# A change to a kernel

A Trainium2 kernel in raw Bass. Each change is traced through the code before it is run; then its result is given, and at the end why.

## The inputs

From the reference program:

~~~python
D_MODEL = 1024
BATCH = 1
SEQ = 256
DEPTH = 4
GRID_W = 64
CTX_LEN = 256
N_MIXERS = 3
N_CONV_LAYERS = (DEPTH + 2) // 3
N_SSM_LAYERS = (DEPTH + 1) // 3
N_ATTN_LAYERS = DEPTH // 3
DEEPNORM_ALPHA = (2 * DEPTH) ** 0.25
DEEPNORM_BETA = (8 * DEPTH) ** -0.25
LN_EPS = 1e-5
RMS_EPS = 1e-6
CONV_WIDTH = 31
SSM_D_INNER = 2 * D_MODEL
SSM_HEAD_DIM = 64
SSM_HEADS = SSM_D_INNER // SSM_HEAD_DIM
SSM_GROUPS = 8
SSM_HPG = SSM_HEADS // SSM_GROUPS
SSM_STATE = 128
SSM_CONV_WIDTH = 5
SSM_CHUNK = 128
SSM_BC = SSM_GROUPS * SSM_STATE
SSM_XBC = SSM_D_INNER + 2 * SSM_BC
SSM_IN = SSM_D_INNER + SSM_XBC + 2 * SSM_HEADS
ATTN_HEAD_DIM = 64
ATTN_HEADS = D_MODEL // ATTN_HEAD_DIM
ATTN_KV_HEADS = 4
ATTN_Q_PER_KV = ATTN_HEADS // ATTN_KV_HEADS
ATTN_QKV = (ATTN_HEADS + 2 * ATTN_KV_HEADS) * ATTN_HEAD_DIM
ATTN_BLOCK = 128
ROPE_THETA = 10000.0
FFN_HIDDEN = -(-8 * D_MODEL // (3 * 256)) * 256
F32 = jnp.float32
kernel_name = "hybrid_conv_ssd_gqa_diffusion_trunk"
~~~

The reference program's inputs, by name, type and shape:

~~~text
x: float32 [1, 256, 1024]
c: float32 [1, 1024]
ctx: float32 [1, 256, 1024]
c_ctx: float32 [1024]
ada_w: float32 [4, 1024, 6144]
ada_b: float32 [4, 6144]
ln_mix_g: float32 [4, 1024]
ln_mix_b: float32 [4, 1024]
ln_ffn_g: float32 [4, 1024]
ln_ffn_b: float32 [4, 1024]
ffn_w1: float32 [4, 1024, 2816]
ffn_w3: float32 [4, 1024, 2816]
ffn_w2: float32 [4, 2816, 1024]
conv_pw1_w: float32 [2, 1024, 2048]
conv_pw1_b: float32 [2, 2048]
conv_dw_w: float32 [2, 31, 1024]
conv_dw_b: float32 [2, 1024]
conv_norm_g: float32 [2, 1024]
conv_norm_b: float32 [2, 1024]
conv_pw2_w: float32 [2, 1024, 1024]
conv_pw2_b: float32 [2, 1024]
ssm_in_w: float32 [1, 1024, 6208]
ssm_conv_w: float32 [1, 5, 4096]
ssm_conv_b: float32 [1, 4096]
ssm_a_log: float32 [1, 64]
ssm_dt_bias: float32 [1, 64]
ssm_d: float32 [1, 32]
ssm_norm_g: float32 [1, 2048]
ssm_out_w: float32 [1, 2048, 1024]
attn_qkv_w: float32 [1, 1024, 1536]
attn_q_norm: float32 [1, 64]
attn_k_norm: float32 [1, 64]
attn_out_w: float32 [1, 1024, 1024]
~~~

## The kernel

This version passes the check below. Parts that the changes do not touch are left out, as marked.

~~~python
from contextlib import ExitStack
import numpy as np
import concourse.bass as bass
from concourse import mybir
F32 = mybir.dt.float32
F32R = mybir.dt.float32r
ALU = mybir.AluOpType
ACT = mybir.ActivationFunctionType
P = 128
D = 1024
KT = D // P
SEG = 256
N = 2 * SEG
DEPTH = 4
MIX, FFN = 0, 1
ALPHA = (2 * DEPTH) ** 0.25
# ... lines 17 to 21 left out
HT = FH // P
FG = HT // 2
DI = 2 * D
GROUPS = 8
HPG = 4
HD = 64
CW = 5
XW = SEG + CW - 1
CH = 128
NC = N // CH
PE_TAPS = {0: 9, 3: 11}
CONV_LAYERS, SSM_LAYER, ATTN_LAYER = (0, 3), 1, 2
# ... lines 34 to 37 left out
FFN_UNITS = 4 * FG + 2 * FG
def mix_base(L):
    return sum(MIXER_UNITS[i] + FFN_UNITS for i in range(L))
def ffn_base(L):
    return mix_base(L) + MIXER_UNITS[L]
UNITS = ffn_base(DEPTH - 1) + FFN_UNITS
NORMS = [("conv", 0), (MIX, 0), (FFN, 0), (MIX, 1), (FFN, 1), (MIX, 2), (FFN, 2), ("conv", 3), (MIX, 3), (FFN, 3)]
OPERANDS = [((MIX, 0), 8), (("conv", 0), 8), ((FFN, 0), 8), ((MIX, 1), 8), (("ssm", 1), 16), ((FFN, 1), 8), ((MIX, 2), 8),
            (("attn", 2), 8), ((FFN, 2), 8), ((MIX, 3), 8), (("conv", 3), 8), ((FFN, 3), 8)]
X_BASE = {key: sum(n for _, n in OPERANDS[:i]) for i, (key, _) in enumerate(OPERANDS)}
# ... lines 48 to 59 left out
PAR, NPAR = params()
CST = {"ident": 0, "mask_f": 128, "mask_b": 256, "rot": 384, "headmean": 512, "cos": 640, "sin": 896, "sel": 1152}
NCST = 1154
def program(nc, xT, condT, par_d, cst_d, adaw, wstream, out_d, layers=DEPTH):
    root = ExitStack()
    with root:
        def sb(name, shape, dt=F32, scope=root):
            return scope.enter_context(nc.sbuf_tensor(name, shape, dt))
        def sem(name):
            return root.enter_context(nc.semaphore(name))
        h = sb("h", [P, KT, N])
        xh = sb("xh", [P, KT, N], F32R)
        xl = sb("xl", [P, KT, N], F32R)
# ... lines 73 to 76 left out
        cst = sb("cst_sb", [P, NCST])
        condraw = sb("condraw", [P, KT, 2])
# ... lines 79 to 85 stand in the diff
        adarow = rs
        credit = sb("credit", [P, 4])
        bank = [root.enter_context(nc.psum_tensor(f"bank{i}", [P, N], F32)) for i in range(8)]
# ... lines 89 to 92 left out
        with ExitStack() as s:
# ... lines 94 to 97 left out
            cacc = sb("cacc", [P, 2, N], F32, s)
            cz = sb("cz", [P, KT * N], F32, s)
# ... lines 100 to 134 left out
        h_landed = sem("h_landed")
# ... lines 136 to 142 left out
        cond_ready = sem("cond_ready")
        x_ready = sem("x_ready")
# ... lines 145 to 156 stand in the diff
        pair_done = {L: sem(f"pair_done{L}") for L in range(layers)}
        gate_done = {L: sem(f"gate_done{L}") for L in range(layers)}
        hid_ready = {L: sem(f"hid_ready{L}") for L in range(layers)}
        cpair_free = {L: sem(f"cpair_free{L}") for L in CONV_LAYERS}
        diag_ready = {L: sem(f"diag_ready{L}") for L in CONV_LAYERS}
        taps_done = {L: sem(f"taps_done{L}") for L in CONV_LAYERS}
        cpair_done = {L: sem(f"cpair_done{L}") for L in CONV_LAYERS}
        cgate_done = {L: sem(f"cgate_done{L}") for L in CONV_LAYERS}
# ... lines 165 to 218 left out
        def segs(L):
            return (0, 1) if L < ATTN_LAYER else (1,)
        def first(L):
            return segs(L)[0] * SEG
        def tok(L):
            return slice(first(L), N)
        WIDE = ffn_base(ATTN_LAYER)
        def ring(n):
            return 2 if n < WIDE else 4
# ... lines 228 to 233 left out
        def col(name, k, width=1):
            at = PAR[name][0]
            return par[:, at + k:at + k + width]
        def modc(L, m, k, c):
            at = (m * KT + k) * 2 + c
            return mod[:, L % 2, at:at + 1]
        def half(a):
            return a.rearrange("p (s t) -> p s t", s=2)
        def lname(which):
            return ("mix", "ffn")[which]
# ... lines 244 to 246 left out
        def _(sp):
            sp.dma_start(par[:, :], par_d).then_inc(par_landed, 16)
            sp.dma_start(condraw[:, :, :], condT).then_inc(par_landed, 16)
            sp.dma_start(cst[:, :], cst_d).then_inc(par_landed, 16)
            sp.dma_start(h[:, :, :], xT).then_inc(h_landed, 16)
            def load(n, slot, split=None):
                if split is not None:
                    sp.wait_ge(split_ready, split)
                sp.dma_start(raw[:, slot, :], wstream[n, :, :]).then_inc(raw_landed[slot], 16)
# ... lines 256 to 258 left out
            with sp.Fori(1, whole // 4) as i:
                for slot in range(4):
                    load(i * 4 + slot, slot, i * 4 + (slot - 3))
# ... lines 262 to 268 stand in the diff
                    sp.dma_start(out_d[:, k, :], h[:, k, :]).then_inc(out_landed, 16)
            sp.wait_ge(out_landed, 16 * KT)
        @block.gpsimd
        def _(pool):
            pool.memset(credit[:, 0:1], 0.0).then_inc(split_free, 2)
            def low_part(base, g=0):
                hi, lo = split_slot(base)
                pool.wait_ge(hi_ready, g * 4 + base + 1)
                pool.tensor_tensor(lo, raw[:, base % 4, :], hi.bitcast(F32), ALU.subtract).then_inc(split_ready, 1)
# ... lines 278 to 286 left out
        def _(act):
# ... lines 288 to 291 left out
            def ada_row_out(c, b):
                act.wait_ge(ada_used, c * 2 + 2)
                act.activation(adarow[:, :], bank[b][:, :], ACT.Copy).then_inc(ada_row, 1)
            def high_part(base, g=0, stride=4):
                hi, _ = split_slot(base)
# ... lines 297 to 300 left out
                act.activation(hi, raw[:, base % 4, :], ACT.Copy).then_inc(hi_ready, 1)
            def high_parts(a, b):
                b = min(b, used)
                for a, b in ((a, min(b, WIDE)), (max(a, WIDE), b)):
                    if b - a >= 8:
                        with act.Fori(0, (b - a) // 4) as i:
                            for c in range(4):
                                high_part(a + c, i)
# ... lines 309 to 344 stand in the diff
                with act.Fori(0, 4) as g:
                    for c in range(3):
                        high_part(mix_base(L) + ring(mix_base(L)) + c, g)
                    for p in range(2):
# ... lines 349 to 353 left out
                        act.activation(act_tmp[:, p, tok(L)], bank[2 * p + 1][:, tok(L)], ACT.Sigmoid,
                                       bias=par[:, bass.ds(g * 2 + (PAR[f"pw1_b{j}"][0] + KT + p), 1)]
                                       ).then_inc(cgate_done[L], 1)
                    high_part(mix_base(L) + ring(mix_base(L)) + 3, g)
                    for p in range(2):
                        act.wait_ge(cpair_free[L], g * 2 + p + 3)
                        for i in range(PE_TAPS[L]):
                            w = par[:, bass.ds(g * (2 * (TAPS + 1)) + (p * (TAPS + 1) + PAR[f"dw{j}"][0] + i), 1)]
                            ins = act.activation(diag[:, p, i, :], cst[:, 0:P], ACT.Copy, scale=w)
                        ins.then_inc(diag_ready[L], 1)
                    if L == 0:
                        for i in range(2):
                            ada_row_out(g * 2 + (EARLY + i), 6)
# ... lines 367 to 384 stand in the diff
                if L + 1 < layers:
                    c0 = CHUNKS * (L + 1)
                    if L > 0:
                        act.wait_ge(x_ready, X_BASE[FFN, L] + 1)
                        load_ada(c0, 0, None)
                        load_ada(c0, 1, None)
                with act.Fori(0, FG) as g:
# ... lines 392 to 396 left out
                    high_part(ffn_base(L) + lead + 2, g)
                    for p in range(2):
                        if p == 0:
                            act.wait_ge(pair_done[L], g + 1)
                        else:
                            act.wait_ge(split_free, unit_done(ffn_base(L) + g * 4 + 3))
                        act.wait_ge(pair_free[L], g * 2 + p + 1)
# ... lines 404 to 410 stand in the diff
                if role < 2:
                    act.activation(zs[:, role, :], bank[role][:, :], ACT.Silu).then_inc(proj_read, 1)
                else:
                    r = role - 2
                    act.activation(xraw[:, r, :, 2:2 + SEG], half(bank[r % 2][:, :]), ACT.Copy).then_inc(proj_read, 1)
            def ssm_silu(g, par, r):
                act.wait_ge(conv_done, g * 4 + r + 1)
                act.activation(xc[:, par, r, :], tmp[:, r % 2, :], ACT.Silu).then_inc(xc_ready, 1)
            def ssm_group(it, gg):
                g = it * 2 + gg
                last = isinstance(it, int) and gg == 1
# ... lines 422 to 452 left out
            def ssm_mixer():
# ... lines 454 to 484 left out
                for g in range(GROUPS):
# ... lines 486 to 493 left out
                    act.activation(rs[:, :], bank[4 + g % 2][:, :], ACT.Ln, scale=4.0, bias=col("eps_rms", 0))
                    act.drain()
# ... lines 496 to 502 stand in the diff
                act.activation(credit[:, 3:4], col("one", 0), ACT.Copy).then_inc(qkv_free, 4)
                def copy_out(g, i, to):
                    for c in range(3):
                        high_part(b + 2 + c, g)
                    for t in range(4):
# ... lines 508 to 511 left out
                        dst, src = to(i, t)
                        act.activation(dst, src, ACT.Copy).then_inc(qkv_free, 1)
# ... lines 514 to 517 left out
                def head_scales(c0, src):
# ... lines 519 to 524 left out
                    for e in range(2):
                        act.activation(rsh[:, e, :], rsh[:, e, :], ACT.Exp, scale=-0.5).then_inc(hrs_ready, 1)
# ... lines 527 to 530 left out
                def numerators(t, s):
                    act.wait_ge(mx_ready, t + 1)
                    act.activation(prob[:, s % 4, :], bank[s % 4][:, :], ACT.Exp, scale=0.125,
                                   bias=asm_[:, s % 4, 1:2], accum_out=asm_[:, s % 4, 2:3]).then_inc(ex_ready, 1)
                def steps(it, last):
                    for s in range(8):
                        if not (last and s == 7):
                            numerators(it * 8 + s + 1, s + 1)
                        act.wait_ge(ptr_done, it * 8 + s + 1)
                        act.activation(pT[:, s % 2, :], bank[4 + s % 2][:, :], ACT.Copy).then_inc(pt_ready, 1)
                numerators(0, 0)
# ... lines 542 to 548 stand in the diff
                load_ada(0, slot, None)
            act.activation(cond[:, :, 0:2], condraw[:, :, :], ACT.Silu).then_inc(cond_ready, 1)
            with act.Fori(0, EARLY) as c:
                load_ada(c + 1, 0, c * 2 + 1)
# ... lines 553 to 572 stand in the diff
                whi, wlo = split_slot(like)
                pe.wait_ge(split_ready, n + 1)
                for t in range(4):
                    if before is not None:
                        before(t)
                    for kk in range(2):
                        w = slice((kk * 4 + t) * P, (kk * 4 + t + 1) * P)
                        hi, lo = xk[kk]
                        for i, (a, b) in enumerate(((whi, hi), (wlo, hi), (whi, lo))):
                            mm = pe.matmul(banks[t][:, cols], a[:, w], b, start=start and kk == 0 and i == 0,
                                           stop=last and kk == 1 and i == 2)
                    if t == 3:
                        mm.then_inc(split_free, 1)
                    elif last and tile_done and tile_done[t] is not None:
                        mm.then_inc(tile_done[t], 1)
            def x_tiles(cols, ku):
                return [(xh[:, 2 * ku + kk, cols], xl[:, 2 * ku + kk, cols]) for kk in range(2)]
            def out_product(n0, L, operand):
# ... lines 591 to 608 stand in the diff
                    pe.wait_ge(ada_landed[s], 16 * (c + 1))
                    for k in range(4):
                        mm = pe.matmul(bank[b][32 * k:32 * k + 32, :], cond[:, 4 * s + k, :], ada[:, s, k, :],
                                       start=s == 0, stop=s == 1)
                    mm.then_inc(ada_used, 1)
            def ada_columns(c, b=5, at=0):
                pe.wait_ge(ada_row, c + 1)
                for q in range(4):
                    mm = pe.matmul(bank[b][:, bass.ds(at + 2 * q, 2)], adarow[:, q * P:(q + 1) * P],
                                   cst[:, CST["sel"]:CST["sel"] + 2], start=True, stop=True)
                mm.then_inc(ada_col, 1)
            def conv_mixer(L):
# ... lines 621 to 629 left out
                def taps(g):
                    for p in range(2):
                        pe.wait_ge(diag_ready[L], g * 2 + p + 1)
                        for i in range(PE_TAPS[L]):
                            mm = pe.matmul(half(bank[4 + p][:, :])[:, segs(L)[0]:2, :], diag[:, p, i, :],
                                           vbuf[:, p, segs(L)[0]:2, i:i + SEG], start=i == 0, stop=i == PE_TAPS[L] - 1)
                        mm.then_inc(taps_done[L], 1)
# ... lines 637 to 646 left out
                with pe.Fori(0, 3) as g:
                    project(g + 1, lambda ku: late_modulation(g, ku))
# ... lines 649 to 658 stand in the diff
                    if t % 2 == 0:
                        pe.wait_ge(pair_free[L], g * 2 + t // 2 + 1)
                with pe.Fori(0, FG) as g:
                    for ku in range(4):
                        pe.wait_ge(x_ready, X_BASE[FFN, L] + 2 * ku + 2)
                        four_tiles(g * 4 + (ffn_base(L) + ku), ffn_base(L) + ku, x_tiles(tok(L), ku), bank[0:4], tok(L),
# ... lines 665 to 672 left out
                n0 = ffn_base(L) + 4 * FG
# ... lines 674 to 677 left out
                for s in range(2):
                    if s == 1 and L + 1 < layers:
                        pe.wait_ge(mod_ready, CHUNKS * (L + 2))
                    banks = bank[4 * s:4 * s + 4]
                    def unit(ku, j, start, last):
                        four_tiles(n0 + FG * s + ku, n0 + FG * s + j, [hid(ku * 2), hid(ku * 2 + 1)], banks, tok(L),
# ... lines 684 to 696 stand in the diff
                for k in range(KT):
                    w = slice(k * P, (k + 1) * P)
                    for i, (a, b) in enumerate(((wh, xh), (wl, xh), (wh, xl))):
                        mm = pe.matmul(to[:, :], a[:, slot, w], b[:, k, :], start=k == 0 and i == 0,
                                       stop=k == KT - 1 and i == 2)
                mm.then_inc(split_free, 1)
            ORDER = ((0, 1, 2, 3), (1, 0, 3, 2))
            def ssm_group(it, gg):
                g = it * 2 + gg
                last = isinstance(it, int) and gg == 1
                B, C, x0 = xc[:, gg, 0, :], xc[:, gg, 1, :], xc[:, gg, 2:4, :]
# ... lines 708 to 782 left out
            def ssm_mixer():
# ... lines 784 to 805 left out
                n0 = mix_base(SSM_LAYER) + 49
                def x16(k):
                    a, b = (xh, xl) if k < KT else (x2h, x2l)
                    return a[:, k % KT, :], b[:, k % KT, :]
                def group_square(g):
                    pe.wait_ge(gsq_ready, 2 * g + 2)
# ... lines 812 to 828 stand in the diff
                def group(g, cols):
                    def before(t):
                        pe.wait_ge(qkv_free, g * 4 + t + 1)
                    for ku in range(4):
                        pe.wait_ge(x_ready, X_BASE[MIX, L] + 2 * ku + 2)
# ... lines 834 to 839 left out
                for c in range(NC):
                    for t in range(2):
                        at = (c % 2) * 2 * P + t * P
                        mm = pe.transpose(bank[6 + c // 2][:, at:at + P], kv[:, t, c * CH:(c + 1) * CH], cst[:, 0:P])
# ... lines 844 to 865 left out
                def steps(it, last):
                    for s in range(9):
# ... lines 868 to 878 left out
                        if s:
# ... lines 880 to 884 left out
                            for c in range(NC):
                                mm = pe.matmul(bank[6 + a][64 * e:64 * e + 64, qt * CH:(qt + 1) * CH], vtok[:, c, v],
# ... lines 887 to 899 left out
            for L in range(layers):
                if L in CONV_LAYERS:
                    conv_mixer(L)
                elif L == SSM_LAYER:
# ... lines 904 to 912 stand in the diff
                dve.wait_ge(ada_used, c * 2 + 2)
                dve.tensor_copy(adarow[:, :], bank[4][:, :]).then_inc(ada_row, 1)
            def ada_to_mod(c, chunk, L):
                dve.wait_ge(ada_col, c + 1)
                dve.tensor_tensor(mod[:, L % 2, bass.ds(chunk * 8, 8)], bank[5][:, 0:8],
                                  par[:, bass.ds(chunk * 8 + (PAR["ada_b"][0] + 96 * L), 8)], ALU.add
                                  ).then_inc(mod_ready, 1)
            def finish_mod(L, scales=(1, 4)):
                dve.drain()
                for m in scales:
                    s = mod[:, L % 2, m * 16:m * 16 + 16]
                    dve.tensor_scalar(s, s, 1.0, None, ALU.add)
                if L in CONV_LAYERS and 4 in scales:
                    gate = mod[:, L % 2, 32:48].rearrange("p (k c) -> p k c", c=2)
                    b = col(f"pw2_b{CONV_LAYERS.index(L)}", 0, KT)
# ... lines 928 to 951 stand in the diff
                    else:
                        dve.wait_ge(split_free, unit_done(n_sweep[s]))
                    for c in segs(L):
# ... lines 955 to 990 stand in the diff
                        dve.wait_ge(taps_done[L], m + 1)
                        dve.scalar_tensor_tensor(
                            vbuf[:, p, lo:2, PAD:PAD + SEG], half(bank[2 * p][:, :])[:, lo:2, :],
                            par[:, bass.ds(m + PAR[f"pw1_b{j}"][0], 1)], half(act_tmp[:, p, :])[:, lo:2, :],
                            ALU.add, ALU.mult).then_inc(cpair_free[L], 1)
                        dve.tensor_copy(dwc[:, p, :],
                                        par[:, bass.ds(m * (TAPS + 1) + PAR[f"dw{j}"][0], TAPS + 1)])
                    dve.drain()
                    for tap in range(PE_TAPS[L], TAPS):
                        for p in range(2):
                            acc = half(cacc[:, p, :])[:, lo:2, :]
                            v = vbuf[:, p, lo:2, tap:tap + SEG]
                            w = dwc[:, p, tap:tap + 1]
                            if tap == PE_TAPS[L]:
                                dve.tensor_scalar(acc, v, w, dwc[:, p, TAPS:TAPS + 1], ALU.mult, ALU.add)
# ... lines 1006 to 1026 stand in the diff
                    dve.drain()
                    dve.tensor_tensor(xl[:, m, tok(L)], z(m), xh[:, m, tok(L)].bitcast(F32), ALU.subtract
                                      ).then_inc(x_ready, 1)
            def ffn(L):
                dve.memset(credit[:, 2:3], 0.0).then_inc(pair_free[L], 2)
                with dve.Fori(0, FG) as g:
# ... lines 1033 to 1072 left out
            ORDER = ((0, 1, 2, 3), (1, 0, 3, 2))
# ... lines 1074 to 1077 left out
                def wide(a, n):
                    shape = list(a.shape)
                    return a.unsqueeze(len(shape)).broadcast_to(shape + [n])
# ... lines 1081 to 1241 left out
            def attn_mixer():
# ... lines 1243 to 1306 left out
                probabilities(0, 0)
                with dve.Fori(0, 3) as it:
# ... lines 1309 to 1323 stand in the diff
                    sweeps = [mix_base(L) + 19, mix_base(L) + 23]
                elif L == SSM_LAYER:
                    ssm_mixer()
                    sweeps = [mix_base(L) + 56, mix_base(L) + 64]
# ... lines 1328 to 1339 stand in the diff
        w = np.concatenate([w, np.zeros((w.shape[0], P - w.shape[1] % P), w.dtype)], axis=1)
    return w.reshape(w.shape[0] // P, P, w.shape[1] // P, P).transpose(0, 2, 1, 3)
# ... lines 1342 to 1344 left out
def weight_units(i, layers=DEPTH):
# ... lines 1346 to 1354 left out
    def sweeps(t, kn):
# ... lines 1356 to 1358 left out
    for L in range(layers):
        if L in CONV_LAYERS:
# ... lines 1361 to 1397 left out
    for L in range(DEPTH):
# ... lines 1399 to 1409 left out
    conv = np.concatenate([np.asarray(i["ssm_conv_w"][0]), np.asarray(i["ssm_conv_b"])])
# ... lines 1411 to 1439 left out
def laid_out(i, layers=DEPTH):
# ... lines 1441 to 1461 left out
~~~

## The check

Each version is built for the chip and then run in the instruction-level simulator with its race detector on. The run must end, and the outputs must be finite and agree with the reference within bounds. A version can fail by a data race, a semaphore race, a deadlock, NaN or inf, wrong values, a read of memory that it has not written, or a refusal by the build. The simulator fills memory that was never written with NaN and refuses most reads of bytes that still belong to an earlier tile.

## Change 1, to the kernel above

~~~diff
--- before.py
+++ after.py
@@ -79,7 +79,8 @@
         cond = sb("cond", [P, KT, 32])
         mod = sb("mod", [P, 2, 96])
         gbias = sb("gbias", [P, KT, 2])
-        meanm = sb("meanm", [P, P])
+        meanm = sb("meanm", [P, 2, P])
+        affine = sb("affine", [P, 56])
         tmp = sb("tmp", [P, 2, N])
         act_tmp = sb("act_tmp", [P, 2, N])
         rs = sb("rs", [P, N])
@@ -145,12 +146,15 @@
         ah_ready = sem("ah_ready")
         y_done = sem("y_done")
         z_ready = sem("z_ready")
-        mean_done = sem("mean_done")
-        zc_ready = sem("zc_ready")
+        shift_done = sem("shift_done")
+        d_ready = sem("d_ready")
         sq_ready = sem("sq_ready")
         sq_used = sem("sq_used")
+        delta_done = sem("delta_done")
+        var_ready = sem("var_ready")
         rstd_ready = sem("rstd_ready")
-        n_ready = sem("n_ready")
+        u_ready = sem("u_ready")
+        xf_ready = sem("xf_ready")
         h_ready = sem("h_ready")
         silu_ready = sem("silu_ready")
         pair_free = {L: sem(f"pair_free{L}") for L in range(layers)}
@@ -262,7 +266,7 @@
             for n in range(whole, used):
                 load(n, n % 4, n - 3)
             for k in range(KT):
-                sp.wait_ge(h_ready, KT * (2 * layers - 1) + k + 1)
+                sp.wait_ge(h_ready, k + 1)
                 if layers == DEPTH:
                     sp.dma_start(out_d[:, k, :], h[:, k, SEG:N]).then_inc(out_landed, 16)
                 else:
@@ -309,36 +313,60 @@
                         a += (b - a) // 4 * 4
                     for n in range(a, b):
                         high_part(n)
-            def residual(L, which):
-                biased = which == MIX and L in CONV_LAYERS
+            def first_residual():
                 for k in range(KT):
-                    act.wait_ge(x_ready, X_BASE[which, L] + k + 1)
-                    for c in segs(L):
+                    act.wait_ge(x_ready, k + 1)
+                    for c in range(2):
                         t = slice(c * SEG, (c + 1) * SEG)
-                        if biased:
-                            ins = act.activation(h[:, k, t], h[:, k, t], ACT.Identity, scale=ALPHA,
-                                                 bias=gbias[:, k, c:c + 1])
-                        else:
-                            ins = act.activation(h[:, k, t], h[:, k, t], ACT.Copy, scale=ALPHA)
+                        ins = act.activation(h[:, k, t], h[:, k, t], ACT.Identity, scale=ALPHA, bias=gbias[:, k, c:c + 1])
                     ins.then_inc(ah_ready, 1)
-            def norm_scale(kind, L, src):
+            def squares(kind, L, src, tiles):
                 li = NORMS.index((kind, L))
-                act.preload_act_table_set("natural_log_exp_and_others")
-                for m in range(KT):
-                    act.wait_ge(zc_ready, KT * li + m + 1)
+                for m in tiles:
+                    act.wait_ge(d_ready, KT * li + m + 1)
                     if m >= 2:
                         act.wait_ge(sq_used, KT * li + m - 1)
                     act.activation(act_tmp[:, m % 2, tok(L)], src(m), ACT.Square).then_inc(sq_ready, 1)
-                act.wait_ge(sq_used, KT * li + KT)
-                act.activation(rs[:, tok(L)], bank[1][:, tok(L)], ACT.Ln, bias=col("eps_ln", 0))
+            def inverse_deviation(kind, L):
+                act.wait_ge(var_ready, NORMS.index((kind, L)) + 1)
+                act.activation(rs[:, tok(L)], tmp[:, 1, tok(L)], ACT.Ln, bias=col("eps_ln", 0))
                 act.drain()
                 act.activation(rs[:, tok(L)], rs[:, tok(L)], ACT.Exp, scale=-0.5).then_inc(rstd_ready, 1)
-            def norm_bias(kind, L):
-                li = NORMS.index((kind, L))
-                for m in range(KT):
-                    act.wait_ge(n_ready, KT * li + m + 1)
-                    act.activation(h[:, m, tok(L)], h[:, m, tok(L)], ACT.Identity,
-                                   bias=col(f"ln_{lname(kind)}_b{L}", m)).then_inc(h_ready, 1)
+            def post_norm(L, which, a, end):
+                li = NORMS.index((which, L))
+                src = lambda m: h[:, m, tok(L)]
+                act.preload_act_table_set("natural_log_exp_and_others")
+                early = end if end <= WIDE else end + 2
+                high_parts(a, early)
+                squares(which, L, src, range(4))
+                high_parts(early, early + 1)
+                squares(which, L, src, range(4, KT))
+                inverse_deviation(which, L)
+                final = which == FFN and L == layers - 1
+                def next_residual(k):
+                    act.wait_ge(x_ready, x0 + k + 1)
+                    act.activation(h[:, k, tok(L)], h[:, k, tok(L)], ACT.Identity, scale=affine[:, 32 + k:33 + k],
+                                   bias=affine[:, 40 + k:41 + k]).then_inc(ah_ready, 1)
+                if final:
+                    for k in range(KT):
+                        act.wait_ge(u_ready, KT * li + k + 1)
+                        act.activation(src(k), src(k), ACT.Identity, scale=col(f"ln_ffn_g{L}", k),
+                                       bias=col(f"ln_ffn_b{L}", k)).then_inc(h_ready, 1)
+                    return
+                x0 = X_BASE[(FFN, L) if which == MIX else (MIX, L + 1)]
+                for k in range(KT):
+                    act.wait_ge(u_ready, KT * li + k + 1)
+                    for c in segs(L):
+                        t = slice(c * SEG, (c + 1) * SEG)
+                        ins = act.activation(act_tmp[:, k % 2, t], h[:, k, t], ACT.Identity,
+                                             scale=affine[:, 2 * k + c:2 * k + c + 1],
+                                             bias=affine[:, 16 + 2 * k + c:17 + 2 * k + c])
+                    ins.then_inc(xf_ready, 1)
+                    if k >= 1:
+                        next_residual(k - 1)
+                    if k == 2:
+                        high_parts(early + 1, end + ring(end))
+                next_residual(KT - 1)
             def conv_mixer(L):
                 j = CONV_LAYERS.index(L)
                 act.preload_act_table_set("sigmoid_and_others")
@@ -367,18 +395,23 @@
                             load_ada(g * 2 + (EARLY + i + 1), 0, g * 4 + (2 * (EARLY + i) + 1))
                             load_ada(g * 2 + (EARLY + i + 1), 1, g * 4 + (2 * (EARLY + i) + 2))
                 n = N - first(L)
-                norm_scale("conv", L, lambda m: cz[:, m * n:(m + 1) * n])
+                li = NORMS.index(("conv", L))
+                act.preload_act_table_set("natural_log_exp_and_others")
+                squares("conv", L, lambda m: cz[:, m * n:(m + 1) * n], range(KT))
+                inverse_deviation("conv", L)
                 act.preload_act_table_set("silu_and_others")
                 for m in range(KT):
-                    act.wait_ge(n_ready, KT * NORMS.index(("conv", L)) + m + 1)
+                    act.wait_ge(u_ready, KT * li + m + 1)
                     z = cz[:, m * n:(m + 1) * n]
-                    act.activation(z, z, ACT.Silu, bias=col(f"cn_b{j}", m)).then_inc(silu_ready, 1)
+                    act.activation(z, z, ACT.Silu, scale=col(f"cn_g{j}", m), bias=col(f"cn_b{j}", m)
+                                   ).then_inc(silu_ready, 1)
                 lead = mix_base(L) + 16 + ring(mix_base(L))
-                high_parts(lead, lead + 2)
                 if L == 0:
+                    high_parts(lead, lead + 2)
                     act.wait_ge(mod_done, 1)
-                residual(L, MIX)
-                high_parts(lead + 2, ffn_base(L) + ring(ffn_base(L)))
+                    first_residual()
+                    lead += 2
+                post_norm(L, MIX, lead, ffn_base(L))
             def ffn(L):
                 act.preload_act_table_set("silu_and_others")
                 lead = ring(ffn_base(L))
@@ -404,7 +437,7 @@
                         act.activation(act_tmp[:, p, tok(L)], bank[2 * p][:, tok(L)], ACT.Silu
                                        ).then_inc(gate_done[L], 1)
                     high_part(ffn_base(L) + lead + 3, g)
-                high_parts(ffn_base(L) + 4 * FG + lead, ffn_base(L) + FFN_UNITS + lead)
+                post_norm(L, FFN, ffn_base(L) + 4 * FG + lead, ffn_base(L) + FFN_UNITS)
             def ssm_project(q, role):
                 n = mix_base(SSM_LAYER) + q
                 act.wait_ge(split_free, unit_done(n))
@@ -496,7 +529,7 @@
                     act.activation(rs[:, :], rs[:, :], ACT.Exp, scale=-0.5).then_inc(grs_ready, 1)
                     if g:
                         high_part(b + 50 + g)
-                high_parts(b + 58, b + 67)
+                post_norm(SSM_LAYER, MIX, b + 58, b + 65)
             def attn_mixer():
                 b = mix_base(ATTN_LAYER)
                 act.preload_act_table_set("natural_log_exp_and_others")
@@ -542,7 +575,7 @@
                 with act.Fori(0, 3) as it:
                     steps(it, False)
                 steps(3, True)
-                high_parts(b + 14, ffn_base(ATTN_LAYER) + ring(ffn_base(ATTN_LAYER)))
+                post_norm(ATTN_LAYER, MIX, b + 14, WIDE)
             act.wait_ge(par_landed, 48)
             act.wait_ge(cleared, 1)
             for slot in range(2):
@@ -553,20 +586,13 @@
                 load_ada(c + 1, 1, c * 2 + 2)
             high_parts(0, 2)
             for L in range(layers):
-                if L not in CONV_LAYERS:
-                    residual(L, MIX)
                 if L in CONV_LAYERS:
                     conv_mixer(L)
                 elif L == SSM_LAYER:
                     ssm_mixer()
                 else:
                     attn_mixer()
-                norm_scale(MIX, L, lambda m: h[:, m, tok(L)])
-                norm_bias(MIX, L)
-                residual(L, FFN)
                 ffn(L)
-                norm_scale(FFN, L, lambda m: h[:, m, tok(L)])
-                norm_bias(FFN, L)
         @block.tensor
         def _(pe):
             def four_tiles(n, like, xk, banks, cols, start, last=False, tile_done=(), before=None):
@@ -591,18 +617,31 @@
                 for s in range(2):
                     for ku in range(4):
                         n = n0 + 4 * s + ku
+                        if s == 1 and ku == 3:
+                            moments(MIX, L, h_tiles(L), range(4))
                         pe.wait_ge(x_ready, X_BASE[operand, L] + (KT if operand == "attn" else 2 * ku + 2))
                         four_tiles(n, n, x_tiles(tok(L), ku), bank[4 * s:4 * s + 4], tok(L), ku == 0, ku == 3,
                                    [y_done] * 3)
-            def norm_sums(kind, L, src):
+                        if s == 1 and ku == 0:
+                            shift(MIX, L, h_tiles(L))
+                moments(MIX, L, h_tiles(L), range(4, KT))
+            def h_tiles(L):
+                return lambda m: h[:, m, tok(L)]
+            def shift(kind, L, src):
                 li = NORMS.index((kind, L))
-                for m in range(KT):
-                    pe.wait_ge(z_ready, KT * li + m + 1)
-                    mm = pe.matmul(bank[0][:, tok(L)], meanm[:, :], src(m), start=m == 0, stop=m == KT - 1)
-                mm.then_inc(mean_done, 1)
-                for m in range(KT):
+                for m in range(4):
+                    pe.wait_ge(z_ready, 4 * li + m + 1)
+                    mm = pe.matmul(bank[0][:, tok(L)], meanm[:, 1, :], src(m), start=m == 0, stop=m == 3)
+                mm.then_inc(shift_done, 1)
+            def moments(kind, L, src, tiles):
+                li = NORMS.index((kind, L))
+                for m in tiles:
+                    pe.wait_ge(d_ready, KT * li + m + 1)
+                    mm = pe.matmul(bank[1][:, tok(L)], meanm[:, 0, :], src(m), start=m == 0, stop=m == KT - 1)
+                    if m == KT - 1:
+                        mm.then_inc(delta_done, 1)
                     pe.wait_ge(sq_ready, KT * li + m + 1)
-                    pe.matmul(bank[1][:, tok(L)], meanm[:, :], act_tmp[:, m % 2, tok(L)], start=m == 0,
+                    pe.matmul(bank[2][:, tok(L)], meanm[:, 0, :], act_tmp[:, m % 2, tok(L)], start=m == 0,
                               stop=m == KT - 1).then_inc(sq_used, 1)
             def ada_rows(c, b=4):
                 for s in range(2):
@@ -649,10 +688,12 @@
                     taps(g)
                 for ku in range(3):
                     late_modulation(3, ku)
-                taps(3)
                 pe.wait_ge(cpair_free[L], 2 + KT)
                 n = N - first(L)
-                norm_sums("conv", L, lambda m: cz[:, m * n:(m + 1) * n])
+                z = lambda m: cz[:, m * n:(m + 1) * n]
+                shift("conv", L, z)
+                taps(3)
+                moments("conv", L, z, range(KT))
                 out_product(mix_base(L) + 16, L, "conv")
             def ffn(L):
                 def before(t):
@@ -684,13 +725,18 @@
                                    start, last, [y_done] * 3)
                     pe.wait_ge(hid_ready[L], HT - 2)
                     unit(0, 0, True, False)
+                    if s == 1:
+                        shift(FFN, L, h_tiles(L))
                     with pe.Fori(0, (FG - 3) // 4) as i:
                         for j in range(1, 5):
                             unit(i * 4 + j, j, False, False)
                     for j in range(1 + (FG - 3) // 4 * 4, FG - 1):
                         unit(j, j, False, False)
+                    if s == 1:
+                        moments(FFN, L, h_tiles(L), range(4))
                     pe.wait_ge(hid_ready[L], HT)
                     unit(FG - 1, FG - 1, False, True)
+                moments(FFN, L, h_tiles(L), range(4, KT))
             def one_tile(q, slot, to):
                 n = q + mix_base(SSM_LAYER)
                 pe.wait_ge(split_ready, n + 1)
@@ -812,17 +858,22 @@
                     if g >= 2:
                         pe.wait_ge(grs_ready, g - 1)
                     for e in range(2):
-                        mm = pe.matmul(bank[4 + g % 2][:, :], meanm[:, :], act_tmp[:, e, :], start=e == 0, stop=e == 1)
+                        mm = pe.matmul(bank[4 + g % 2][:, :], meanm[:, 0, :], act_tmp[:, e, :], start=e == 0, stop=e == 1)
                     mm.then_inc(gsq_used, 1)
                 group_square(0)
                 for s in range(2):
                     for ku in range(8):
                         if s == 0 and ku + 1 < GROUPS:
                             group_square(ku + 1)
+                        if s == 1 and ku == 7:
+                            moments(MIX, SSM_LAYER, h_tiles(SSM_LAYER), range(4))
                         pe.wait_ge(x_ready, X_BASE["ssm", SSM_LAYER] + 2 * ku + 2)
                         n = n0 + 8 * s + ku
                         four_tiles(n, n, [x16(2 * ku), x16(2 * ku + 1)], bank[4 * s:4 * s + 4], tok(SSM_LAYER), ku == 0,
                                    ku == 7, [y_done] * 3)
+                        if s == 1 and ku == 0:
+                            shift(MIX, SSM_LAYER, h_tiles(SSM_LAYER))
+                moments(MIX, SSM_LAYER, h_tiles(SSM_LAYER), range(4, KT))
             def attn_mixer():
                 L = ATTN_LAYER
                 b = mix_base(L)
@@ -904,9 +955,7 @@
                     ssm_mixer()
                 else:
                     attn_mixer()
-                norm_sums(MIX, L, lambda m: h[:, m, tok(L)])
                 ffn(L)
-                norm_sums(FFN, L, lambda m: h[:, m, tok(L)])
         @block.vector
         def _(dve):
             def ada_to_sbuf(c):
@@ -928,24 +977,55 @@
                     for c in range(2):
                         dve.tensor_tensor(gbias[:, :, c], gate[:, :, c], b, ALU.mult)
                 dve.drain()
-            def modulate(L, which, k):
-                if (which, L) == (MIX, 0):
-                    dve.wait_ge(h_landed, 16)
-                else:
-                    dve.wait_ge(h_ready, KT * (2 * L + which - 1) + k + 1)
-                both = (which, L) == (MIX, ATTN_LAYER)
-                for c in (0, 1) if both else segs(L):
+            def first_operand(k):
+                for c in range(2):
                     t = slice(c * SEG, (c + 1) * SEG)
-                    sc, sh = modc(L, 3 * which + 1, k, c), modc(L, 3 * which, k, c)
+                    sc, sh = modc(0, 1, k, c), modc(0, 0, k, c)
                     dve.tensor_scalar(xh[:, k, t], h[:, k, t], sc, sh, ALU.mult, ALU.add)
                     dve.tensor_scalar(tmp[:, k % 2, t], h[:, k, t], sc, sh, ALU.mult, ALU.add)
                 dve.drain()
-                t = slice(0, N) if both else tok(L)
-                dve.tensor_tensor(xl[:, k, t], tmp[:, k % 2, t], xh[:, k, t].bitcast(F32), ALU.subtract
+                dve.tensor_tensor(xl[:, k, :], tmp[:, k % 2, :], xh[:, k, :].bitcast(F32), ALU.subtract
                                   ).then_inc(x_ready, 1)
-            def residual_sum(L, which, n_sweep):
+            def fold_affine(L, which):
+                nl, m = (L, 3) if which == MIX else (L + 1, 0)
+                g, b = (col(f"ln_{lname(which)}_{x}{L}", 0, KT) for x in "gb")
+                two = lambda a: a.rearrange("p (k c) -> p k c", c=2)
+                wide = lambda a: a.unsqueeze(2).broadcast_to([P, KT, 2])
+                sc, sh = (two(mod[:, nl % 2, i * 16:i * 16 + 16]) for i in (m + 1, m))
+                dve.tensor_tensor(two(affine[:, 0:16]), sc, wide(g), ALU.mult)
+                dve.tensor_tensor(two(affine[:, 16:32]), sc, wide(b), ALU.mult)
+                dve.tensor_scalar(affine[:, 32:40], g, ALPHA, None, ALU.mult)
+                dve.tensor_scalar(affine[:, 40:48], b, ALPHA, None, ALU.mult)
+                dve.drain()
+                dve.tensor_tensor(two(affine[:, 16:32]), two(affine[:, 16:32]), sh, ALU.add)
+                if which == FFN and nl in CONV_LAYERS:
+                    dve.tensor_tensor(affine[:, 40:48], affine[:, 40:48], gbias[:, :, 1], ALU.add)
+            def deviations(kind, L, src):
+                li = NORMS.index((kind, L))
+                t = tok(L)
+                dve.wait_ge(delta_done, li + 1)
+                dve.tensor_copy(tmp[:, 0, t], bank[1][:, t])
+                dve.drain()
+                dve.tensor_tensor(tmp[:, 1, t], tmp[:, 0, t], tmp[:, 0, t], ALU.mult)
+                dve.drain()
+                dve.wait_ge(sq_used, KT * li + KT)
+                dve.tensor_tensor(tmp[:, 1, t], bank[2][:, t], tmp[:, 1, t], ALU.subtract).then_inc(var_ready, 1)
+                for m in range(3):
+                    centre(src(m), L)
+                dve.drain()
+            def centre(z, L):
+                dve.tensor_tensor(z, z, tmp[:, 0, tok(L)], ALU.subtract)
+            def normalise(kind, L, m, src):
+                li = NORMS.index((kind, L))
+                if m == 0:
+                    dve.wait_ge(rstd_ready, li + 1)
+                dve.tensor_tensor(src(m), src(m), rs[:, tok(L)], ALU.mult).then_inc(u_ready, 1)
+            def post_norm(L, which, n_sweep):
+                li = NORMS.index((which, L))
+                src = lambda m: h[:, m, tok(L)]
+                final = which == FFN and L == layers - 1
                 dve.wait_ge(ah_ready, KT * (2 * L + which) + KT)
-                for m in range(KT):
+                def residual_sum(m, done):
                     s, t = divmod(m, 4)
                     if t < 3:
                         dve.wait_ge(y_done, 6 * (2 * L + which) + 3 * s + t + 1)
@@ -955,36 +1035,52 @@
                         u = slice(c * SEG, (c + 1) * SEG)
                         ins = dve.scalar_tensor_tensor(h[:, m, u], bank[m][:, u], modc(L, 3 * which + 2, m, c),
                                                        h[:, m, u], ALU.mult, ALU.add)
-                    ins.then_inc(z_ready, 1)
-            def centre(kind, L, src):
-                li = NORMS.index((kind, L))
-                dve.wait_ge(mean_done, li + 1)
-                for m in range(KT):
-                    dve.tensor_tensor(src(m), src(m), bank[0][:, tok(L)], ALU.subtract).then_inc(zc_ready, 1)
-            def scaled(kind, L, m, z, gain):
-                li = NORMS.index((kind, L))
-                if m == 0:
-                    dve.wait_ge(rstd_ready, li + 1)
-                dve.scalar_tensor_tensor(z, z, gain, rs[:, tok(L)], ALU.mult, ALU.mult).then_inc(n_ready, 1)
-            def post_norm(L, which, then=None):
-                src = lambda m: h[:, m, tok(L)]
-                centre(which, L, src)
-                for m in range(KT):
-                    scaled(which, L, m, src(m), col(f"ln_{lname(which)}_g{L}", m))
-                    if then is not None and m >= 2:
-                        modulate(*then, m - 2)
-                if then is not None:
-                    modulate(*then, KT - 2)
-                    modulate(*then, KT - 1)
+                    ins.then_inc(done, 1)
+                for m in range(4):
+                    residual_sum(m, z_ready)
+                if not final:
+                    fold_affine(L, which)
+                dve.wait_ge(shift_done, li + 1)
+                for m in range(4):
+                    dve.tensor_tensor(src(m), src(m), bank[0][:, tok(L)], ALU.subtract).then_inc(d_ready, 1)
+                for m in range(4, KT):
+                    dve.tensor_tensor(src(m), src(m), bank[0][:, tok(L)], ALU.subtract)
+                dve.drain()
+                for m in range(4, KT):
+                    residual_sum(m, d_ready)
+                deviations(which, L, src)
+                x0 = None if final else X_BASE[(FFN, L) if which == MIX else (MIX, L + 1)]
+                def low(k):
+                    dve.wait_ge(xf_ready, xf_before + k + 1)
+                    dve.tensor_tensor(xl[:, k, tok(L)], act_tmp[:, k % 2, tok(L)], xh[:, k, tok(L)].bitcast(F32),
+                                      ALU.subtract).then_inc(x_ready, 1)
+                xf_before = KT * (2 * L + which)
+                for k in range(KT):
+                    normalise(which, L, k, src)
+                    dve.drain()
+                    if not final:
+                        for c in segs(L):
+                            t = slice(c * SEG, (c + 1) * SEG)
+                            dve.tensor_scalar(xh[:, k, t], h[:, k, t], affine[:, 2 * k + c:2 * k + c + 1],
+                                              affine[:, 16 + 2 * k + c:17 + 2 * k + c], ALU.mult, ALU.add)
+                    if k + 3 < KT:
+                        centre(src(k + 3), L)
+                    if k and not final:
+                        low(k - 1)
+                if not final:
+                    dve.drain()
+                    low(KT - 1)
             def conv_mixer(L):
                 j = CONV_LAYERS.index(L)
+                li = NORMS.index(("conv", L))
                 lo = segs(L)[0]
                 dve.memset(vbuf[:, :, :, 0:PAD], 0.0)
                 dve.memset(vbuf[:, :, :, PAD + SEG:VW], 0.0)
                 dve.memset(credit[:, 2:3], 0.0).then_inc(cpair_free[L], 2)
                 dve.memset(credit[:, 3:4], 0.0).then_inc(taps_done[L], 2)
                 n = N - first(L)
-                with dve.Fori(0, 4) as g:
+                z = lambda m: cz[:, m * n:(m + 1) * n]
+                def pair(g, last, counted):
                     for p in range(2):
                         m = g * 2 + p
                         dve.wait_ge(cgate_done[L], m + 1)
@@ -1006,21 +1102,40 @@
                             else:
                                 dve.scalar_tensor_tensor(acc, v, w, acc, ALU.mult, ALU.add)
                         dve.drain()
+                        if last and tap == PE_TAPS[L] + 4:
+                            dve.wait_ge(shift_done, li + 1)
+                            for m in range(KT - 2):
+                                dve.tensor_tensor(z(m), z(m), bank[0][:, tok(L)], ALU.subtract).then_inc(d_ready, 1)
+                    if last:
+                        for p in range(2):
+                            acc = cacc[:, p, tok(L)]
+                            dve.tensor_tensor(acc, acc, bank[0][:, tok(L)], ALU.subtract)
+                        dve.drain()
                     for p in range(2):
                         m = g * 2 + p
                         dve.wait_ge(taps_done[L], m + 3)
-                        dve.tensor_tensor(cz[:, bass.ds(m * n, n)], cacc[:, p, tok(L)], bank[4 + p][:, tok(L)], ALU.add
-                                          ).then_inc(z_ready, 1)
+                        ins = dve.tensor_tensor(cz[:, bass.ds(m * n, n)], cacc[:, p, tok(L)], bank[4 + p][:, tok(L)],
+                                                ALU.add)
+                        if last:
+                            ins.then_inc(d_ready, 1)
+                        elif counted:
+                            ins.then_inc(z_ready, 1)
+                with dve.Fori(0, 2) as g:
+                    pair(g, False, True)
+                pair(2, False, False)
+                pair(3, True, False)
+                deviations("conv", L, z)
                 if L == 0:
                     dve.wait_ge(ada_col, CHUNKS)
                     dve.tensor_tensor(mod[:, 0, 8 * EARLY:96], bank[7][:, 0:96 - 8 * EARLY],
                                       col("ada_b", 8 * EARLY, 96 - 8 * EARLY), ALU.add).then_inc(mod_ready, CHUNKS - EARLY)
                     finish_mod(0, (4,))
                     dve.memset(credit[:, 2:3], 0.0).then_inc(mod_done, 1)
-                z = lambda m: cz[:, m * n:(m + 1) * n]
-                centre("conv", L, z)
                 for m in range(KT):
-                    scaled("conv", L, m, z(m), col(f"cn_g{j}", m))
+                    normalise("conv", L, m, z)
+                    if m + 3 < KT:
+                        centre(z(m + 3), L)
+                    dve.drain()
                 for m in range(KT):
                     dve.wait_ge(silu_ready, KT * j + m + 1)
                     dve.tensor_copy(xh[:, m, tok(L)], z(m))
@@ -1309,15 +1424,17 @@
                     steps(it, False)
                 steps(3, True)
             dve.memset(cond[:, :, :], 0.0).then_inc(cleared, 1)
-            dve.memset(meanm[:, :], 1.0 / D)
+            dve.memset(meanm[:, 0, :], 1.0 / D)
+            dve.memset(meanm[:, 1, :], 2.0 / D)
             dve.drain()
             dve.wait_ge(par_landed, 48)
             with dve.Fori(0, EARLY) as c:
                 ada_to_sbuf(c)
                 ada_to_mod(c, c, 0)
             finish_mod(0, (1,))
+            dve.wait_ge(h_landed, 16)
             for k in range(KT):
-                modulate(0, MIX, k)
+                first_operand(k)
             for L in range(layers):
                 if L in CONV_LAYERS:
                     conv_mixer(L)
@@ -1328,12 +1445,10 @@
                 else:
                     attn_mixer()
                     sweeps = [mix_base(L) + 15, mix_base(L) + 19]
-                residual_sum(L, MIX, sweeps)
-                post_norm(L, MIX, (L, FFN))
+                post_norm(L, MIX, sweeps)
                 ffn(L)
                 n0 = ffn_base(L) + 4 * FG
-                residual_sum(L, FFN, [n0 + FG - 1, n0 + 2 * FG - 1])
-                post_norm(L, FFN, (L + 1, MIX) if L + 1 < layers else None)
+                post_norm(L, FFN, [n0 + FG - 1, n0 + 2 * FG - 1])
 def tiles(w):
     w = np.asarray(w)
     if w.shape[1] % P:
~~~

### Trace

1. Hunks in order.
 - Allocation: `meanm` becomes [P,2,P] and `affine` [P,56] is new, so each partition grows by 512 + 224 bytes.
 - Semaphores: `mean_done`, `zc_ready` and `n_ready` go; `shift_done`, `d_ready`, `delta_done`, `var_ready`, `u_ready` and `xf_ready` come.
 - SP: the output waits on `h_ready` at k+1.
 - ACT: `first_residual`, `squares`, `inverse_deviation` and `post_norm`; the `high_parts` calls move.
 - PE: `shift` (bank 0) and `moments` (banks 1 and 2) go inside the second sweeps; conv runs `shift` before `taps(3)`.
 - DVE: `first_operand`, `fold_affine`, `deviations`, `centre`, `normalise`, a new `post_norm`, and conv `pair`.

2. Algebra. `meanm[:,1,:]` is 2/D, so four tiles (512 rows) give s, the mean of the first half. Tiles 0..3 become z−s. Tiles 4..7 get αh−s and then + gate·y, which is also z−s. Bank 1 is δ = mean(d), bank 2 is mean(d²), and `tmp[:,1]` = bank2−δ². Centring by δ and scaling by rs gives the same norm. The next operand is sc·g·u + sc·b + sh, which matches columns 0:16 and 16:32. The residual is αg·u + αb, plus `gbias[:, :, 1]` into layer 3, where `segs(2)` is (1,). Scales carry their +1 from `finish_mod`. Columns used end at 48 of 56.

3. Counts.
 - `z_ready`: 4 per norm; conv gets 2 trips × 2. At ("conv",3), li = 7 and the wait starts at 29 after 28 increments.
 - `d_ready`: 4+4 in `post_norm`, 6+2 in conv, so 8 each.
 - `u_ready`: 8 in every norm.
 - `ah_ready`: 8 from `first_residual`, then 8 per non-final `post_norm`. The wait for (FFN,0) is 8·1+8 = 16, which matches.
 - `xf_ready`: base KT*(2L+which), 8 per non-final `post_norm`.
 - `h_ready`: only the final norm's 8; SP waits 1..8.

4. Can PE and ACT block each other in layer 0's out product? Sweep 1 is units 20..23, end = 24, and the ring is 2 below WIDE. ACT does `high_parts(20, 24)`; with two slots, unit 23 needs unit 21 freed, which is ku 1. PE's `shift` after ku 0 needs `z_ready` 5..8, which needs all of `ah_ready`; ACT gave that in `first_residual` before these parts. PE's `moments(range(4))` comes after unit 22, and ACT is then in `squares(range(4))`. Square m=2 needs `sq_used` 9 and PE supplies it. `high_parts(early, early+1)` is unit 24 and needs unit 22, already freed. No cycle.

5. Wide ring: for end > WIDE, early = end+2; with four slots, unit end+1 needs end−3 and unit end+2 needs end−2. Both precede PE's `moments(range(4))`. At end == WIDE, unit WIDE is taken after the first four squares. Its wait line is left out, but even a wait on unit WIDE−1 would be met, since PE's last unit needs only parts and squares already issued. FFN: FG = 11, so sweep 1 runs unit 0, then 1..8, then 9, then moments, then 10. SSM: end is b+65, and moments stand before b+64.

6. Does `mod_done` deadlock? ACT waits for it in `first_residual`. DVE gives it after `deviations("conv")`, whose inputs are PE `moments` and ACT `squares`, both earlier in their queues. `ada_col` CHUNKS comes from `late_modulation(3, ku)`, before `shift`. It closes.

7. Conv, last pair by hand. `taps_done` starts at 2, and taps(0..2) bring 8. DVE m=6,7 wait for 7,8, so vbuf is written without taps(3), and `cpair_free` reaches 10 = 2+KT. PE then writes bank 0, whose projection reader (m=6) is finished. Banks 2 and 3 are also read by then: `act_tmp` m=7 came after ACT's sigmoid. After tap PE_TAPS+4 DVE waits for `shift_done`; `shift` itself reads only z tiles 0..3, from the counted trips. Tiles 4 and 5 are uncounted DVE writes; drains lie between them and their in-place subtraction. The final waits are 9,10, given by taps(3). taps(3) overwrites banks 4,5 only after diag for `cpair_free` 9 and 10, later on DVE than pair 2's bank reads.

8. Is bank 0 overwritten under a reader? `shift` at m=0 waits for z_ready of tile 0, whose increment sits on the reader of bank 0. In `post_norm`, banks 1 and 2 are written after `d_ready`, which DVE issues after residual sums 0..3. Sweep 1 uses banks 4..7. DVE reads bank 1 after `delta_done`, while PE may write bank 2 only. DVE reads bank 2 after all of `sq_used`. The next project waits for `x_ready`, later than those reads. The Trainium skill's PSUM page makes two engines on one bank and quadrant an error; every pair here is separated.

9. DVE read-after-write. The Trainium skill's VectorE page says the pipeline flush does not protect a same-engine dependent read. Residual sums 0..3 are followed by the drain in `fold_affine`. The final norm skips that: is its subtraction exposed? `dve.wait_ge(shift_done, li + 1)` follows PE's waits on all four completions, so it is ordered. Sums 4..7 are covered by `delta_done`. `tmp` has drains after the copy and the square. `centre(src(k+3))` at trip k is followed by trip k+1's drain, before normalise k+3; k=0..2 drain in `deviations`. `low(k-1)` reads xh written before trip k's drain. The tail has its own drain.

10. `act_tmp` slot k%2: ACT trip k+2 follows `next_residual(k)`, which waits for `x_ready` x0+k+1, the increment of `low(k)`. That same wait also protects h[:,k] from being overwritten while the xh `tensor_scalar` reads it. Squares begin after `d_ready`; the third waits for PE. PE and ACT reads of h are complete before centring through `delta_done` and `sq_used` KT.

11. `affine`: written after the `ah_ready` wait, so all ACT reads of the last norm are done. Its last write is followed by the drain before sums 4..7, and ACT first reads after `u_ready`. The mod of layer L+1 must be finished in the DVE `ffn(L)`, partly left out; the old `modulate` read it at the same later side of `ffn(L)`, and PE's sweep 1 waits `CHUNKS * (L + 2)`. xh is rewritten after `delta_done`, when PE has issued and completed the out product.

12. `rs` doubles as `adarow`. ACT's Ln follows `var_ready`, which follows PE moments, which follow `ada_columns`. `tmp[:,1]` is read by ACT, and DVE waits for `rstd_ready` before going on.

13. Operands: the DVE instructions take one PSUM tensor each; scalars are [P,1] F32; Identity and Copy were used under these table sets already. xh from DVE and `act_tmp` from ACT may differ in a last bit, but xl is taken against `act_tmp`, so the pair still sums to it. The SBUF total cannot be formed from the printed lines; the growth is 736 bytes.

14. Weighing: no fault was reached. The riskiest access is PE's write of bank 0 within the second sweep, closed by `pe.wait_ge(z_ready, 4 * li + m + 1)`; next is the undrained final-norm subtraction, closed by `shift_done`. What remains is hidden waits, the SBUF total, and cancellation in E[d²]−δ², which should be small because s is near the mean. The forecast is that the version passes.

Verdict before the run: it passes the check (chance of passing: 83 in 100).

### Result

The version passed the check.

## Why change 1 passed

A near version failed with a data race:

~~~text
RaceCondition: Single-core race (core 0)
READ(cz) without proper synchronization with prior op WRITE(cz) which is DVE instruction #277, but this READ is only synchronized with DVE instructions through #274.
Prior Instruction I-9821 : DVE TensorTensor out=[dt.float32@cz_set+1536:[[4096, 128], [1, 512]]] in=[dt.float32@cz_set+1536:[[4096, 128], [1, 512]], dt.float32@tmp_set:[[1024, 128], [1, 512]]] op=AluOpType.subtract 
Current Instruction I-9826 : DVE TensorTensor out=[dt.float32@cz_set+1536:[[4096, 128], [1, 512]]] in=[dt.float32@cz_set+1536:[[4096, 128], [1, 512]], dt.float32@rs_set:[[512, 128], [1, 512]]] op=AluOpType.mult  update:S[u_ready]++1
~~~

From that version to this one:

~~~diff
--- before.py
+++ after.py
@@ -1013,4 +1013,5 @@
                 for m in range(3):
                     centre(src(m), L)
+                dve.drain()
             def centre(z, L):
                 dve.tensor_tensor(z, z, tmp[:, 0, tok(L)], ALU.subtract)
@@ -1135,4 +1136,5 @@
                     if m + 3 < KT:
                         centre(z(m + 3), L)
+                    dve.drain()
                 for m in range(KT):
                     dve.wait_ge(silu_ready, KT * j + m + 1)
~~~

It could most easily have broken in the conv norm's DVE loop. Trip m normalises tile m and, while m + 3 < KT, `centre(z(m + 3), L)` rewrites tile m+3 in place. Trip 3 reads what trip 0 wrote, on the same engine and with no semaphore between. The `dve.drain()` closing each trip orders them.

The near version lacked that drain. Its message names this pair: `cz_set+1536` with 512 elements is tile 3 at n = 512, so layer 0. The write is the subtraction of `tmp` (centre), the read is the multiplication by `rs` with `u_ready` (normalise). The write is #277, while synchronisation reached #274. That fits the last drain in `finish_mod(0, (4,))`, followed likely by the `credit` memset, normalise 0 and centre 3.

The drain added after `for m in range(3)` covers tiles 0 to 2. In layer 0 `finish_mod`'s drains already covered them; in `post_norm` and layer 3's conv nothing else printed orders tile 0's centre before normalise 0, since `rstd_ready` vouches only through `var_ready`, issued earlier. A run that fails there: not run.

The rule comes from the message. The VectorE page agrees: the automatic flush does not make a same-engine read-after-write safe.

On a chip. No chip run of this version is shown, and a pass in the simulator leaves that open.

The trace in hindsight. The forecast was right. Step 9 came nearest to the deciding hazard: it followed `centre(src(k+3))` to the next trip's drain and tiles 0 to 2 to the drain in `deviations`. It walked only the `post_norm` loop; the conv loop, where the near version failed, was not traced.

Step 8, "whose increment sits on the reader of bank 0", is false for conv: there `z_ready` sits on the add that reads `bank[4 + p]`, and bank 0 is guarded by `cpair_free` at 10, as step 7 found.

Step 6, "ACT waits for it in `first_residual`", misplaces the wait: `act.wait_ge(mod_done, 1)` stands in ACT's `conv_mixer`, just before that call. Its conclusion is unchanged.

Step 12, "DVE waits for `rstd_ready` before going on", is false: three centres, and layer 0's mod work, come first; none writes `tmp[:, 1]`.

Steps 5, 11 and 13 left hidden waits, the DVE `ffn` and the SBUF total open; the pass settles them for the checker, and cancellation within its bounds.

To carry over. When a DVE loop is software-pipelined so that one trip writes in place a tile that a later trip reads, find the drain or semaphore wait between write and read for the prologue tiles and in every copy of the loop.
